# A change to a kernel

A Trainium2 kernel in Tile for eight cores. Each change is traced through the code before it is run; then its result is given, and at the end why.

## The reference

~~~python
import math
import jax, jax.numpy as jnp
from jax import lax
import numpy as np
D_MODEL = 2048
BATCH = 1
SEQ = 512
DEPTH = 1
CHUNK = 64
LEFT_CHUNKS = 8
BAND = LEFT_CHUNKS + 1
N_HEADS = 16
HEAD_DIM = 64
ATTN_WIDTH = N_HEADS * HEAD_DIM
MAX_REL = 128
POOL_WINDOWS = (2, 4, 8, 16)
N_POOL_GROUPS = len(POOL_WINDOWS)
POOL_WIDTH = D_MODEL // 2
POOL_GROUP = POOL_WIDTH // N_POOL_GROUPS
IN_WIDTH = 3 * ATTN_WIDTH + POOL_WIDTH + 2 * D_MODEL
D_FF = ((8 * D_MODEL + 3 * 256 - 1) // (3 * 256)) * 256
EPS = 1e-6
NEG_INF = -1e30
kernel_name = "hybrid_chunk_attn_pool_gated_block"
def rms_norm(x, g):
    xf = x.astype(jnp.float32)
    y = xf * lax.rsqrt(jnp.mean(xf * xf, axis=-1, keepdims=True) + EPS)
    return (y * g.astype(jnp.float32)).astype(x.dtype)
def chunked_rel_attention(q, k, v, rel_bias):
    B, S, _ = q.shape
    nc = S // CHUNK
    qc = q.reshape(B, nc, CHUNK, N_HEADS, HEAD_DIM)
    pad = ((0, 0), (LEFT_CHUNKS * CHUNK, 0), (0, 0))
    kp = jnp.pad(k, pad).reshape(B, nc + LEFT_CHUNKS, CHUNK, N_HEADS, HEAD_DIM)
    vp = jnp.pad(v, pad).reshape(B, nc + LEFT_CHUNKS, CHUNK, N_HEADS, HEAD_DIM)
    band_idx = jnp.arange(nc)[:, None] + jnp.arange(BAND)[None, :]
    kb = kp[:, band_idx].reshape(B, nc, BAND * CHUNK, N_HEADS, HEAD_DIM)
    vb = vp[:, band_idx].reshape(B, nc, BAND * CHUNK, N_HEADS, HEAD_DIM)
    scale = 1.0 / math.sqrt(HEAD_DIM)
    s = jnp.einsum('bnihd,bnjhd->bhnij', qc, kb).astype(jnp.float32) * scale
    i = jnp.arange(CHUNK)
    j = jnp.arange(BAND * CHUNK)
    dist = LEFT_CHUNKS * CHUNK + i[:, None] - j[None, :]
    rel_idx = jnp.clip(dist, -MAX_REL, MAX_REL) + MAX_REL
    bias = rel_bias.astype(jnp.float32)[:, rel_idx]
    key_pos = (jnp.arange(nc)[:, None] - LEFT_CHUNKS) * CHUNK + j[None, :]
    valid = key_pos >= 0
    s = s + bias[None, :, None]
    s = jnp.where(valid[None, None, :, None, :], s, NEG_INF)
    p = jax.nn.softmax(s, axis=-1).astype(v.dtype)
    o = jnp.einsum('bhnij,bnjhd->bnihd', p, vb)
    return o.reshape(B, S, ATTN_WIDTH)
def multiscale_pool(u, pool_w, pool_scale):
    B, S, _ = u.shape
    uf = u.astype(jnp.float32)
    cs = jnp.concatenate([jnp.zeros((B, 1, POOL_WIDTH), jnp.float32),
                          jnp.cumsum(uf, axis=1)], axis=1)
    t = jnp.arange(S)
    outs = []
    for g, w in enumerate(POOL_WINDOWS):
        sl = slice(g * POOL_GROUP, (g + 1) * POOL_GROUP)
        lo = jnp.maximum(t + 1 - w, 0)
        cnt = (t + 1 - lo).astype(jnp.float32)[None, :, None]
        mean = (cs[:, 1:, sl] - cs[:, lo, sl]) / cnt
        outs.append(mean - uf[..., sl])
    d = jnp.stack(outs, axis=2).astype(u.dtype)
    y = jnp.einsum('bsgc,gce->bsge', d, pool_w).reshape(B, S, POOL_WIDTH)
    return y * pool_scale
def swiglu(h, w_gate_up, w_down):
    gu = h @ w_gate_up
    gate, up = gu[..., :D_FF], gu[..., D_FF:]
    return (jax.nn.silu(gate) * up) @ w_down
def setup_float32(seed: int = 0) -> dict:
    key = jax.random.key(0)
    ks = jax.random.split(key, 16)
    f32 = jnp.float32
    def nrm(k, shape, fan_in):
        return jax.random.normal(k, shape, f32) * (fan_in ** -0.5)
    def gain(k, shape):
        return 1.0 + 0.02 * jax.random.normal(k, shape, f32)
    return {
        "x": jax.random.normal(ks[0], (BATCH, SEQ, D_MODEL), f32),
        "norm_mix": gain(ks[1], (DEPTH, D_MODEL)),
        "w_in": nrm(ks[2], (DEPTH, D_MODEL, IN_WIDTH), D_MODEL),
        "rel_bias": 0.1 * jax.random.normal(ks[3], (DEPTH, N_HEADS, 2 * MAX_REL + 1), f32),
        "pool_w": nrm(ks[4], (DEPTH, N_POOL_GROUPS, POOL_GROUP, POOL_GROUP), POOL_GROUP),
        "pool_scale": gain(ks[5], (DEPTH, POOL_WIDTH)),
        "w_branch_a": nrm(ks[6], (DEPTH, ATTN_WIDTH, D_MODEL), ATTN_WIDTH),
        "w_branch_b": nrm(ks[7], (DEPTH, POOL_WIDTH, D_MODEL), POOL_WIDTH),
        "w_out": nrm(ks[8], (DEPTH, D_MODEL, D_MODEL), D_MODEL),
        "norm_ffn": gain(ks[9], (DEPTH, D_MODEL)),
        "w_gate_up": nrm(ks[10], (DEPTH, D_MODEL, 2 * D_FF), D_MODEL),
        "w_down": nrm(ks[11], (DEPTH, D_FF, D_MODEL), D_FF),
        "norm_final": gain(ks[12], (D_MODEL,)),
    }
def reference_float32(x, norm_mix, w_in, rel_bias, pool_w, pool_scale, w_branch_a, w_branch_b,
              w_out, norm_ffn, w_gate_up, w_down, norm_final):
    a0 = 3 * ATTN_WIDTH
    a1 = a0 + POOL_WIDTH
    a2 = a1 + D_MODEL
    for l in range(DEPTH):
        h = rms_norm(x, norm_mix[l])
        z = h @ w_in[l]
        q = z[..., :ATTN_WIDTH]
        k = z[..., ATTN_WIDTH:2 * ATTN_WIDTH]
        v = z[..., 2 * ATTN_WIDTH:a0]
        u = z[..., a0:a1]
        gate_a = jax.nn.sigmoid(z[..., a1:a2])
        gate_b = jax.nn.sigmoid(z[..., a2:])
        y_a = chunked_rel_attention(q, k, v, rel_bias[l])
        y_b = multiscale_pool(u, pool_w[l], pool_scale[l])
        merged = gate_a * (y_a @ w_branch_a[l]) + gate_b * (y_b @ w_branch_b[l])
        x = x + merged @ w_out[l]
        x = x + swiglu(rms_norm(x, norm_ffn[l]), w_gate_up[l], w_down[l])
    return rms_norm(x, norm_final)
_drawn_inputs = setup_float32
def setup_float32(seed=0):
    import zlib
    import numpy as np
    out = dict(_drawn_inputs(seed))
    spreads = {}
    factors = {'norm_mix': 5.199,
     'rel_bias': 8.0,
     'pool_scale': 5.705,
     'norm_ffn': 14.193,
     'norm_final': 8.448}
    for name, (base, spread) in spreads.items():
        noise = np.random.default_rng([zlib.crc32(name.encode()), seed]).standard_normal(out[name].shape)
        drawn = base * np.exp(spread * noise) if base else spread * noise
        out[name] = __import__('jax').numpy.asarray(drawn.astype(out[name].dtype))
    for name, factor in factors.items():
        out[name] = (out[name] * factor).astype(out[name].dtype)
    return out
def setup_inputs():
    return {k: jnp.asarray(v).astype(jnp.bfloat16) for k, v in setup_float32(0).items()}
def reference(**inputs):
    out = reference_float32(**{k: v.astype(jnp.float32) for k, v in inputs.items()})
    return jax.tree.map(lambda v: v.astype(jnp.bfloat16), out)
~~~

## The kernel

This version passes the check below.

~~~python
import math
from contextlib import ExitStack
import ml_dtypes
import numpy as np
import concourse.bass as bass
import concourse.tile as tile
from concourse import mybir
BF = mybir.dt.bfloat16
F32 = mybir.dt.float32
ACT = mybir.ActivationFunctionType
ALU = mybir.AluOpType
AX = mybir.AxisListType
ALL = ("core_a", "core_b", "hbm")
GROUPS = [list(range(8))]
D = 2048
S = 512
FF = 5632
FFC = 704
EPS = 1e-6
def input_shard_spec():
    return {
        "w_branch_a": (None, None, ALL),
        "w_branch_b": (None, None, ALL),
        "w_out": (None, None, ALL),
        "w_down": (None, None, ALL),
    }
def _consts():
    ident = np.eye(128)
    cb = np.concatenate([np.fliplr(ident), 2.0 * ident, np.ones((128, 2))], axis=1).astype(ml_dtypes.bfloat16)
    band = np.zeros((4, 128, 3, 128), np.float32)
    for g, w in enumerate((2, 4, 8, 16)):
        for t in range(128):
            n = min(t + 1, w)
            for s in range(max(0, t + 1 - w), t + 1):
                band[g, s, 0, t] += 1.0 / n
                band[g, s, 1, t] += 1.0 / w
            band[g, t, 0, t] -= 1.0
            band[g, t, 1, t] -= 1.0
            for s in range(t + 1 - w, 0):
                band[g, 128 + s, 2, t] += 1.0 / w
    return cb, band.reshape(4 * 128, 384).astype(ml_dtypes.bfloat16)
def kernel(tc, ins, outs):
    nc = tc.nc
    cb_np, band_np = _consts()
    cb_d = nc.inline_tensor(cb_np, name="c_bf")
    band_d = nc.inline_tensor(band_np, name="c_band")
    x = ins["x"][0]
    w_in = ins["w_in"][0]
    rb = ins["rel_bias"][0]
    out = outs[0][0]
    pid = nc.partition_id(engines=[mybir.EngineType.SP])
    es = ExitStack()
    with es:
        cp = es.enter_context(tc.sbuf_pool(name="cp", bufs=1))
        wp = es.enter_context(tc.sbuf_pool(name="wp", bufs=1))
        rp = es.enter_context(tc.sbuf_pool(name="rp", bufs=1))
        sp = es.enter_context(tc.sbuf_pool(name="sp", bufs=2))
        ps = es.enter_context(tc.psum_pool(name="ps", bufs=1))
        def mm_ps(nm="mm"):
            return ps.tile([128, 512], F32, tag="mm", bufs=6, name=nm)
        def tr_ps(nm="tr"):
            return ps.tile([128, 1024], BF, tag="tr", bufs=2, name=nm)
        cb = cp.tile([128, 258], BF, name="cb")
        anti = cb[:, 0:128]
        ident2 = cb[:, 128:256]
        ones = cb[:, 256:257]
        ident_t = cp.tile([128, 128], BF, name="ident")
        ident = ident_t[:]
        nc.gpsimd.memset(ident, 1.0)
        nc.gpsimd.affine_select(out=ident, in_=ident, compare_op=ALU.is_equal, fill=0.0, base=0, pattern=[[-1, 128]],
                                channel_multiplier=1)
        wa = wp.tile([128, 8, 256], BF, name="wa")
        wc = wp.tile([128, 8, 256], BF, name="wc")
        wo = wp.tile([128, 16, 256], BF, name="wo")
        wgu = wp.tile([128, 16, 2 * FFC], BF, name="wgu")
        mall = [rp.tile([128, 8, 516], BF, name=f"mall{h}") for h in range(2)]
        xall = [rp.tile([128, 8, 516], BF, name=f"xall{h}") for h in range(2)]
        yall = xall
        ypay = [rp.tile([128, 512], BF, name=f"ypay{h}") for h in range(2)]
        mpay = [rp.tile([128, 512], BF, name=f"mpay{h}") for h in range(2)]
        xpay = [rp.tile([128, 516], BF, name=f"xpay{h}") for h in range(2)]
        Rb = cp.tile([128, 512], F32, name="Rb")
        R2b = cp.tile([128, 512], F32, name="R2b")
        rcol = cp.tile([128, 4], F32, name="rcol")
        tg = cp.tile([128, 2, 4, 256], BF, name="tg")
        x1 = [cp.tile([128, 2, 256], BF, name=f"x1_{h}") for h in range(2)]
        aT = [cp.tile([128, 6, 256], BF, name=f"aT{h}") for h in range(2)]
        gv = cp.tile([16, 128], BF, name="gv")
        gv2 = cp.tile([10, 128], BF, name="gv2")
        gT = cp.tile([128, 26], F32, name="gT")
        gfin = cp.tile([128, 256], BF, name="gfin")
        gmix, psc, gffn = gT[:, 0:16], gT[:, 16:24], gT[:, 24:26]
        mhalf = cp.tile([128, 2], F32, name="mhalf")
        nc.gpsimd.memset(mhalf[:], -0.5)
        warm = cp.tile([128, 512], BF, name="warm")
        nc.vector.memset(warm[:], 1.0)
        s1 = es.enter_context(ExitStack())
        s1p = s1.enter_context(tc.sbuf_pool(name="s1p", bufs=1))
        xT = s1p.tile([128, 16, 512], BF, name="xT")
        win = s1p.tile([128, 16, 1024], BF, name="win")
        qk = s1p.tile([128, 2, 512], BF, name="qk")
        vu = s1p.tile([128, 4, 256], BF, name="vu")
        han = s1p.tile([128, 2, 2, 128], BF, name="han")
        band = s1p.tile([128, 3, 128], BF, name="band")
        pwT = s1p.tile([128, 2, 1024], BF, name="pwT")
        xo = cp.tile([128, 4, 256], BF, name="xo")
        rbx = ypay[1][0:2, :]
        rfar = s1p.tile([2, 1], F32, name="rfar")
        sqj = wc[:].rearrange("p k n -> p (k n)")
        xr = [s1p.tile([128, 2048], BF, name=f"xr{t}", tag="xr", bufs=2) for t in range(4)]
        wb = s1p.tile([128, 8, 256], BF, name="wb", tag="xr", bufs=2)
        dp = es.enter_context(tc.tile_pool(name="dp", bufs=1, space=bass.MemoryType.DRAM))
        rbd = dp.tile([2, 512], BF, name="rbd")
        ld = nc.sync.dma_start
        lda = nc.scalar.dma_start
        def wcols(k0, n, ks=slice(0, 16)):
            return w_in[128 * ks.start:128 * ks.stop, bass.ds(pid * n + k0, n)].rearrange("(k p) n -> p k n", p=128)
        def loads():
            lda(out=gv[:], in_=ins["norm_mix"][0].rearrange("(k p) -> k p", p=128))
            for c in (0, 1024):
                ld(out=xr[0][:, c:c + 1024], in_=x[0:128, c:c + 1024])
            ld(out=xr[1][:], in_=x[128:256, :])
            ld(out=rbx[:, 0:257], in_=rb[bass.ds(pid * 2, 2), :])
            for k in range(0, 16, 4):
                ld(out=win[:, k:k + 4, 512:768], in_=wcols(4096, 256, slice(k, k + 4)))
            nc.vector.tensor_copy(rfar[:], rbx[:, 256:257])
            nc.vector.tensor_scalar(rbx[:, 0:257], rbx[:, 0:257], rfar[:], 8.0, op0=ALU.subtract, op1=ALU.mult)
            nc.vector.memset(rbx[:, 257:512], 0.0)
            ld(out=win[:, :, 768:1024], in_=wcols(6144, 256))
            ld(out=rbd[:], in_=rbx)
            ld(out=win[:, :, 0:128], in_=wcols(0, 128))
            ld(out=cb[:], in_=cb_d[:, :])
            src = rbd[0:1, 1:129]
            for h in range(2):
                ld(out=han[:, h], in_=bass.AP(tensor=src.tensor, offset=src.offset + 512 * h, ap=[[1, 128], [128, 2], [1, 128]]))
            ld(out=win[:, :, 128:256], in_=wcols(1024, 128))
            nc.sync.dma_start_transpose(out=xT[:, :, 256:512], in_=x[256:512, :])
            for n, c0 in enumerate((2048, 3072)):
                ld(out=win[:, :, 256 + n * 128:384 + n * 128], in_=wcols(c0, 128))
            nc.sync.dma_start_transpose(out=pwT[:], in_=ins["pool_w"][0].rearrange("g c e -> (g c) e"))
            ld(out=xr[2][:], in_=x[256:384, :])
            ld(out=xr[3][:], in_=x[384:512, :])
            ld(out=gv2[0:8, :], in_=ins["pool_scale"][0].rearrange("(k p) -> k p", p=128))
            ld(out=gv2[8:10, :], in_=ins["norm_ffn"][0, bass.ds(pid * 256, 256)].rearrange("(k p) -> k p", p=128))
            ld(out=band[:], in_=band_d[bass.ds((pid // 2) * 128, 128), :].rearrange("p (a t) -> p a t", a=3))
            ld(out=wa[:], in_=ins["w_branch_a"][0].rearrange("(k p) n -> p k n", p=128))
            ld(out=wb[:], in_=ins["w_branch_b"][0].rearrange("(k p) n -> p k n", p=128))
        wguv = ins["w_gate_up"][0]
        def load_gu(pieces):
            for c0, f0, w, k0, k1 in pieces:
                nc.gpsimd.memset(wgu[0:1, k0:k0 + 1, c0:c0 + 1], 0.0)
            for c0, f0, w, k0, k1 in pieces:
                ld(out=wgu[:, k0:k1, c0:c0 + w],
                   in_=wguv[k0 * 128:k1 * 128, bass.ds(pid * FFC + f0, w)].rearrange("(k p) n -> p k n", p=128))
        GA = [(0, 0, 704, k, k + 4) for k in range(0, 16, 4)]
        UP = [(768, FF, 640, k, k + 4) for k in range(0, 16, 4)]
        UL = [(704, FF + 640, 64, 0, 16)]
        mm = nc.tensor.matmul
        def rstd(dst, ss):
            nc.vector.tensor_scalar(dst, ss, 1.0 / D, EPS, op0=ALU.mult, op1=ALU.add)
            nc.gpsimd.tensor_tensor(dst, dst, mhalf[:, 0:dst.shape[-1]], ALU.pow)
        def rows_rep(cols):
            rxs = []
            for c in cols:
                hi = sp.tile([128, 128], BF, name="rxh", bufs=4)
                lo = sp.tile([128, 128], BF, name="rxl", bufs=4)
                nc.vector.tensor_copy(hi[:], c.to_broadcast([128, 128]))
                nc.vector.tensor_tensor(lo[:], c.to_broadcast([128, 128]), hi[:], ALU.subtract)
                rxs.append((hi, lo))
            return rxs
        def rows_bcast(dst, rxs):
            p = mm_ps("rbc")
            for i, (hi, lo) in enumerate(rxs):
                for n, rx in enumerate((hi, lo)):
                    mm(p[:, 128 * i:128 * (i + 1)], lhsT=rx[:], rhs=ident, start=(n == 0), stop=(n == 1))
            nc.vector.tensor_copy(dst, p[:, 0:256])
        def bc3(ap2, n):
            return ap2.unsqueeze(1).to_broadcast([128, n, ap2.shape[-1]])
        def warmup():
            p = mm_ps("warm")
            for _ in range(7):
                mm(p[:], lhsT=warm[:, 0:128], rhs=warm[:], start=True, stop=True)
        def gains(c0, gv):
            n = gv.shape[0]
            p = tr_ps("gtr")
            nc.tensor.transpose(p[:, 0:n], gv[:], ident[0:n, 0:n])
            nc.vector.tensor_copy(gT[:, c0:c0 + n], p[:, 0:n])
        def xpose(t, on_act):
            for b in range(2):
                p = ps.tile([128, 1024], BF, tag="mm", bufs=6, name="xtr")
                for j in range(8):
                    k = 8 * b + j
                    nc.tensor.transpose(p[:, 128 * j:128 * (j + 1)], xr[t][:, 128 * k:128 * (k + 1)], ident)
                if b in on_act:
                    for j in range(8):
                        k = 8 * b + j
                        nc.scalar.activation(xT[:, k, 128 * t:128 * (t + 1)], p[:, 128 * j:128 * j + 128], ACT.Copy,
                                             scale=gmix[:, k:k + 1])
                else:
                    for j in (0, 4):
                        k = 8 * b + j
                        g = gmix[:, k:k + 4].unsqueeze(2).to_broadcast([128, 4, 128])
                        nc.vector.tensor_tensor(xT[:, k:k + 4, 128 * t:128 * (t + 1)],
                                                p[:, 128 * j:128 * j + 512].rearrange("p (k t) -> p k t", k=4), g, ALU.mult)
        def xstat(t):
            ss = sp.tile([128, 1], F32, name="ss")
            if t == 3:
                nc.vector.scalar_tensor_tensor(sqj, xr[t][:], 1.0, xr[t][:], op0=ALU.mult, op1=ALU.mult, accum_out=ss[:])
            else:
                nc.scalar.activation(sqj, xr[t][:], ACT.Square, accum_out=ss[:])
            rstd(rcol[:, t:t + 1], ss[:])
        def rb_half(hf):
            rows_bcast(Rb[:, 256 * hf:256 * hf + 256], rows_rep([rcol[:, 2 * hf + i:2 * hf + i + 1] for i in range(2)]))
        def proj(p, hf, c0, m, ks=range(16)):
            tk = slice(256 * hf, 256 * hf + 256)
            for k in ks:
                mm(p[:, 256 * m:256 * m + 256], lhsT=win[:, k, c0 + 128 * m:c0 + 128 * m + 128], rhs=xT[:, k, tk],
                   start=(k == 0), stop=(k == 15))
        def qk_evac(p, hf):
            tk = slice(256 * hf, 256 * hf + 256)
            nc.vector.tensor_tensor(qk[:, :, tk], p[:].rearrange("p (m t) -> p m t", m=2), bc3(Rb[:, tk], 2), ALU.mult)
        def vu_mm(t):
            p = mm_ps("vup")
            for k in range(16):
                mm(p[:, 0:256], lhsT=xT[:, k, 128 * t:128 * t + 128], rhs=win[:, k, 256:512], start=(k == 0), stop=(k == 15))
            nc.scalar.activation(vu[:, t, :], p[:, 0:256], ACT.Copy, scale=rcol[:, t:t + 1])
        def gates_evac(p, hf, ab):
            tk = slice(256 * hf, 256 * hf + 256)
            z = sp.tile([128, 2, 256], F32, name="zg", tag="zf")
            nc.vector.tensor_tensor(z[:], p[:].rearrange("p (m t) -> p m t", m=2), bc3(Rb[:, tk], 2), ALU.mult)
            nc.scalar.activation(tg[:, hf, 2 * ab:2 * ab + 2, :], z[:], ACT.Tanh, scale=0.5)
        def gates(hf, ab):
            p = mm_ps("gp")
            for m in range(2):
                proj(p, hf, 512 + 256 * ab, m)
            gates_evac(p, hf, ab)
        Ps, PTs = {}, {}
        def scores(t):
            P = Ps[t] = s1p.tile([128, 2, 512], BF, name="P", bufs=2)
            nk = 128 * (t + 1)
            sps = []
            for h in range(2):
                s = mm_ps("sp")
                sps.append(s)
                hp = slice(64 * h, 64 * h + 64)
                mm(s[:, 0:nk], lhsT=qk[hp, 0, 128 * t:128 * t + 128], rhs=qk[hp, 1, 0:nk], start=True, stop=False)
            for h in range(2):
                s = sps[h]
                if t >= 1:
                    mm(s[:, nk - 256:nk - 128], lhsT=han[:, h, 1, :], rhs=anti, start=False, stop=False)
                mm(s[:, nk - 128:nk], lhsT=han[:, h, 0, :], rhs=anti, start=False, stop=True)
                mx = sp.tile([128, 1], F32, name="mx")
                nc.vector.tensor_reduce(mx[:], s[:, 0:nk], AX.X, ALU.max)
                nb = sp.tile([128, 1], F32, name="nb")
                nc.vector.tensor_scalar(nb[:], mx[:], -0.125, None, op0=ALU.mult)
                sm = sp.tile([128, 1], F32, name="sm")
                nc.scalar.activation(P[:, h, 0:nk], s[:, 0:nk], ACT.Exp, bias=nb[:], scale=0.125, accum_out=sm[:])
                rs = sp.tile([128, 1], F32, name="rs")
                nc.vector.reciprocal(rs[:], sm[:])
                nc.vector.tensor_scalar(P[:, h, 0:nk], P[:, h, 0:nk], rs[:], None, op0=ALU.mult)
        def ptrans(t):
            P = Ps[t]
            nk = 128 * (t + 1)
            pt = tr_ps("ptr")
            for h in range(2):
                for j in range(t + 1):
                    nc.tensor.transpose(pt[:, 512 * h + 128 * j:512 * h + 128 * j + 128], P[:, h, 128 * j:128 * j + 128], ident)
            PT = PTs[t] = s1p.tile([128, 2, 512], BF, name="PT", bufs=2)
            nc.vector.tensor_copy(PT[:, :, 0:nk], pt[:].rearrange("p (h k) -> p h k", h=2)[:, :, 0:nk])
        def pv(yp, t):
            PT = PTs[t]
            c0 = 128 * (t % 2)
            for h in range(2):
                for j in range(t + 1):
                    mm(yp[64 * h:64 * h + 64, c0:c0 + 128], lhsT=vu[:, j, 64 * h:64 * h + 64],
                       rhs=PT[:, h, 128 * j:128 * j + 128], start=(j == 0), stop=(j == t))
            mm(yp[:, 256 + c0:256 + c0 + 128], lhsT=vu[:, t, 128:256], rhs=band[:, 0 if t == 0 else 1, :],
               start=True, stop=(t == 0))
            if t >= 1:
                mm(yp[:, 256 + c0:256 + c0 + 128], lhsT=vu[:, t - 1, 128:256], rhs=band[:, 2, :], start=False, stop=True)
        def y_evac(yp, hf):
            nc.scalar.activation(ypay[hf][:], yp[:], ACT.Copy)
        def fold_scale():
            for k in range(8):
                nc.vector.tensor_scalar(wb[:, k, :], wb[:, k, :], psc[:, k:k + 1], None, op0=ALU.mult)
        def gain_half(hf):
            tk = slice(256 * hf, 256 * hf + 256)
            for k in range(16):
                nc.vector.tensor_scalar(xT[:, k, tk], xT[:, k, tk], gmix[:, k:k + 1], None, op0=ALU.mult)
        def fold_mm(g):
            p = mm_ps("wcp")
            for a in range(2):
                for e in range(2):
                    mm(p[:, 256 * a:256 * a + 256], lhsT=pwT[:, e, 256 * g + 128 * a:256 * g + 128 * a + 128],
                       rhs=wb[:, 2 * g + e, :], start=(e == 0), stop=(e == 1))
            nc.scalar.activation(wc[:, 2 * g:2 * g + 2, :], p[:].rearrange("p (a n) -> p a n", a=2), ACT.Copy)
        def merge(hf):
            pa, pb = mm_ps("pa"), mm_ps("pb")
            for m in range(2):
                for k in range(8):
                    mm(pa[:, 256 * m:256 * m + 256], lhsT=wa[:, k, 128 * m:128 * m + 128],
                       rhs=yall[hf][:, k, 0:256], start=(k == 0), stop=(k == 7))
                for k in range(8):
                    mm(pb[:, 256 * m:256 * m + 256], lhsT=wc[:, k, 128 * m:128 * m + 128],
                       rhs=yall[hf][:, k, 256:512], start=(k == 0), stop=(k == 7))
                c = slice(256 * m, 256 * m + 256)
                t1 = sp.tile([128, 256], F32, name="t1", tag="zf")
                t2 = sp.tile([128, 256], F32, name="t2", tag="zf")
                nc.vector.scalar_tensor_tensor(t1[:], tg[:, hf, m, :], 1.0, pa[:, c], op0=ALU.add, op1=ALU.mult)
                nc.vector.scalar_tensor_tensor(t2[:], tg[:, hf, 2 + m, :], 1.0, pb[:, c], op0=ALU.add, op1=ALU.mult)
                nc.vector.tensor_tensor(mpay[hf][:, c], t1[:], t2[:], ALU.add)
        def wout(hf):
            sq = sp.tile([128, 2, 256], BF, name="sq1", bufs=1)
            for m in range(2):
                p = mm_ps("op")
                c = slice(256 * m, 256 * m + 256)
                for k in range(16):
                    mm(p[:, 0:256], lhsT=wo[:, k, 128 * m:128 * m + 128],
                       rhs=mall[hf][:, k // 2, 256 * (k % 2):256 * (k % 2) + 256], start=(k == 0), stop=False)
                for i in range(2):
                    mm(p[:, 128 * i:128 * i + 128], lhsT=xo[:, 2 * hf + i, 128 * m:128 * m + 128], rhs=ident2,
                       start=False, stop=(i == 1))
                nc.scalar.activation(sq[:, m, :], p[:, 0:256], ACT.Square, scale=0.5)
                nc.vector.tensor_scalar(xpay[hf][:, c], p[:, 0:256], 0.5, gffn[:, m:m + 1], op0=ALU.mult, op1=ALU.mult)
                nc.vector.tensor_scalar(x1[hf][:, m, :], p[:, 0:256], 0.5, None, op0=ALU.mult)
            return sq
        def x_stats(hf, sq):
            p = mm_ps("ssp")
            for i in range(2):
                for m in range(2):
                    mm(p[:, i:i + 1], lhsT=sq[:, m, 128 * i:128 * i + 128], rhs=ones, start=(m == 0), stop=(m == 1))
            nc.vector.tensor_copy(xpay[hf][:, 512:514], p[:, 0:2])
            nc.vector.tensor_tensor(xpay[hf][:, 514:516], p[:, 0:2], xpay[hf][:, 512:514], ALU.subtract)
        def ffn_rows(hf):
            ss = sp.tile([128, 2], F32, name="ss2")
            nc.vector.tensor_reduce(ss[:], xall[hf][:, :, 512:516].rearrange("p r (l t) -> p t r l", l=2), AX.XY, ALU.add)
            r2 = sp.tile([128, 2], F32, name="r2")
            rstd(r2[:], ss[:])
            return rows_rep([r2[:, i:i + 1] for i in range(2)])
        def ffn_bcast(hf, r2):
            rows_bcast(R2b[:, 256 * hf:256 * hf + 256], r2)
        def gu_mm(hf, p, c, c0):
            for k in range(16):
                mm(p[:, c:c + 256], lhsT=wgu[:, k, c0:c0 + 128], rhs=xall[hf][:, k // 2, 256 * (k % 2):256 * (k % 2) + 256],
                   start=(k == 0), stop=(k == 15))
        def gu_last_mm(hf):
            p = mm_ps("gup")
            gu_mm(hf, p, 0, 640)
            return p
        def gu_last_evac(hf, p):
            tk = slice(256 * hf, 256 * hf + 256)
            z = sp.tile([128, 256], F32, name="zf5", tag="zf")
            nc.vector.tensor_tensor(z[:], p[:, 0:256], R2b[:, tk], ALU.mult)
            s = sp.tile([128, 256], F32, name="sf5", tag="sf")
            nc.scalar.activation(s[64:128, :], z[0:64, :], ACT.Silu)
            nc.vector.tensor_tensor(aT[hf][64:128, 5, :], s[64:128, :], z[64:128, :], ALU.mult)
        def gu_tile_mm(hf, j):
            p = mm_ps("gup")
            for gu in range(2):
                gu_mm(hf, p, 256 * gu, gu * 768 + 128 * j)
            return p
        def gu_tile_evac(hf, j, p):
            tk = slice(256 * hf, 256 * hf + 256)
            z = sp.tile([128, 2, 256], F32, name="zf")
            nc.vector.tensor_tensor(z[:], p[:].rearrange("p (m t) -> p m t", m=2), bc3(R2b[:, tk], 2), ALU.mult)
            s = sp.tile([128, 256], F32, name="sf")
            nc.scalar.activation(s[:], z[:, 0, :], ACT.Silu)
            nc.vector.tensor_tensor(aT[hf][:, j, :], s[:], z[:, 1, :], ALU.mult)
        def gu_tile(hf, j):
            gu_tile_evac(hf, j, gu_tile_mm(hf, j))
        MAN = {mybir.EngineType.PE, mybir.EngineType.Pool, mybir.EngineType.Activation, mybir.EngineType.SP}
        with tc.manual_schedule(engines=MAN):
            loads()
            warmup()
            gains(0, gv)
            xpose(0, (1,))
            xpose(1, (1,))
            xstat(0)
            xstat(1)
            ga = [mm_ps("gp") for m in range(2)]
            for k in (0, 8):
                for m in range(2):
                    proj(ga[m], 0, 512, m, range(k, k + 8))
            p = mm_ps("gp")
            for m in range(2):
                proj(p, 0, 768, m)
            rb_half(0)
            for m in range(2):
                z = sp.tile([128, 256], F32, name="zg0", tag="zf")
                nc.vector.tensor_tensor(z[:], ga[m][:, 256 * m:256 * m + 256], Rb[:, 0:256], ALU.mult)
                nc.scalar.activation(tg[:, 0, m, :], z[:], ACT.Tanh, scale=0.5)
            gates_evac(p, 0, 1)
            for h in range(2):
                nc.vector.memset(han[0:64, h, 0, 0:64], -1e30)
            p = mm_ps("qkp")
            for m in range(2):
                proj(p, 0, 0, m)
            qk_evac(p, 0)
            gain_half(1)
            scores(0)
            scores(1)
            pqk = mm_ps("qkp")
            for m in range(2):
                proj(pqk, 1, 0, m)
        with tc.collective(replica_groups=GROUPS, sems=6,
                           shared_outs=[b[:] for b in (*mall, *xall)]) as cc:
            def bcast(i, dst, src, whole):
                inc = cc.remote_dma_broadcast_einops(dst, src, remote_sem=cc.sems[i], repeat="R p f -> S p R f")
                cc.wait_inc(cc.sems[i], inc, acquire=[whole])
            with tc.manual_schedule(engines=MAN):
                vu_mm(0)
                ptrans(0)
                ptrans(1)
                vu_mm(1)
                yp = mm_ps("yp")
                pv(yp, 0)
                pv(yp, 1)
                y_evac(yp, 0)
                xstat(2)
                xstat(3)
                bcast(0, yall[0][:, :, 0:512], ypay[0][:], yall[0][:])
                nc.gpsimd.memset(wo[0:1, 0:1, 0:1], 0.0)
                ld(out=wo[:], in_=ins["w_out"][0].rearrange("(k p) n -> p k n", p=128))
                ld(out=xo[:], in_=x[:, bass.ds(pid * 256, 256)].rearrange("(t p) n -> p t n", p=128))
                load_gu(UL + GA)
                vu_mm(2)
                rb_half(1)
                qk_evac(pqk, 1)
                gains(16, gv2)
                fold_scale()
                vu_mm(3)
                scores(2)
                for g in range(4):
                    fold_mm(g)
                scores(3)
                merge(0)
                bcast(2, mall[0][:, :, 0:512], mpay[0][:], mall[0][:])
                ptrans(2)
                ptrans(3)
                p = mm_ps("gp")
                proj(p, 1, 512, 0)
                yp = mm_ps("yp")
                pv(yp, 2)
                pv(yp, 3)
                y_evac(yp, 1)
                bcast(1, yall[1][:, :, 0:512], ypay[1][:], yall[1][:])
                load_gu(UP[:3])
                ld(out=gfin[:], in_=ins["norm_final"][bass.ds(pid * 256, 256)].unsqueeze(0).to_broadcast([128, 256]))
                proj(p, 1, 512, 1)
                gates_evac(p, 1, 0)
                sq = wout(0)
                p = mm_ps("gp")
                proj(p, 1, 768, 0)
                x_stats(0, sq)
                bcast(4, xall[0][:], xpay[0][:], xall[0][:])
                load_gu(UP[3:])
                proj(p, 1, 768, 1)
                gates_evac(p, 1, 1)
                merge(1)
                bcast(3, mall[1][:, :, 0:512], mpay[1][:], mall[1][:])
                s1.close()
                s2p = es.enter_context(tc.sbuf_pool(name="s2p", bufs=1, reuse_waits="tile"))
                wdn = s2p.tile([128, 44, 256], BF, name="wdn")
                actall = [s2p.tile([128, 8, 1280], BF, name=f"actall{h}") for h in range(2)]
                hx = [s2p.tile([128, 8, 256], BF, name=f"hx{h}") for h in range(2)]
                xfp = [s2p.tile([128, 258], BF, name=f"xfp{t}") for t in range(4)]
                xf = [mall[t // 2][:, :, 258 * (t % 2):258 * (t % 2) + 258] for t in range(4)]
                nc.gpsimd.memset(wdn[0:1, 0:41:8, 0:1], 0.0)
                nc.gpsimd.memset(wdn[64:65, 40:41, 0:1], 0.0)
                wdv = ins["w_down"][0]
                wd5 = wdv.rearrange("(c r) n -> r c n", c=8)
                for j in range(5):
                    ld(out=wdn[:, 8 * j:8 * j + 8, :], in_=wd5[128 * j:128 * j + 128, :, :])
                for e in range(2):
                    ld(out=wdn[64 * e:64 * e + 64, 40:44, :], in_=wd5[640:704, e::2, :])
                r2 = ffn_rows(0)
                pl = gu_last_mm(0)
                p = gu_tile_mm(0, 0)
                ffn_bcast(0, r2)
                gu_last_evac(0, pl)
                gu_tile_evac(0, 0, p)
                sq = wout(1)
                gu_tile(0, 1)
                x_stats(1, sq)
                bcast(5, xall[1][:], xpay[1][:], xall[1][:])
        def down_mm(t, c0, w):
            hf, i = t // 2, t % 2
            p = mm_ps("dn")
            tk = slice(128 * i, 128 * i + 128)
            for j in range(6):
                for c in range(8 if j < 5 else 4):
                    if j < 5:
                        lt = actall[hf][:, c, 256 * j + 128 * i:256 * j + 128 * i + 128]
                    else:
                        lt = hx[hf][:, 2 * c, tk]
                    mm(p[:, 0:w], lhsT=lt, rhs=wdn[:, 8 * j + c, c0:c0 + w], start=(j == 0 and c == 0), stop=(j == 5 and c == 3))
                if j == 0:
                    for m in range(w // 128):
                        mm(p[:, 128 * m:128 * m + 128], lhsT=x1[hf][:, c0 // 128 + m, tk], rhs=ident, start=False, stop=False)
            return p
        def down_evac(t, p, c0, w):
            ss = sp.tile([128, 1], F32, name="ssf", bufs=3)
            x2 = sp.tile([128, 256], F32, name="x2")
            sj = sp.tile([128, 256], BF, name="sqf")
            nc.vector.tensor_copy(x2[:, 0:w], p[:, 0:w])
            nc.vector.scalar_tensor_tensor(sj[:, 0:w], x2[:, 0:w], 1.0 / D, x2[:, 0:w], op0=ALU.mult, op1=ALU.mult, accum_out=ss[:])
            nc.vector.tensor_tensor(xfp[t][:, c0:c0 + w], x2[:, 0:w], gfin[:, c0:c0 + w], ALU.mult)
            return ss
        def down_stats(t, ss, more=0.0):
            tot = sp.tile([128, 1], F32, name="ssh")
            nc.vector.tensor_scalar(xfp[t][:, 256:257], ss[:], EPS / 8, more, op0=ALU.add, op1=ALU.add)
            nc.vector.tensor_scalar(tot[:], ss[:], EPS / 8, more, op0=ALU.add, op1=ALU.add)
            nc.vector.tensor_tensor(xfp[t][:, 257:258], tot[:], xfp[t][:, 256:257], ALU.subtract)
        with tc.collective(replica_groups=GROUPS, sems=8,
                           shared_outs=[b[:] for b in (*actall, *hx, *mall)]) as cc:
            def send_act(hf, i):
                return cc.remote_dma_broadcast_einops(actall[hf][:, :, 512 * i:min(512 * i + 512, 1280)],
                                                      aT[hf][:, 2 * i:min(2 * i + 2, 5), :].rearrange("p j t -> p (j t)"),
                                                      remote_sem=cc.sems[hf], repeat="R p f -> S p R f")
            def send_last(hf):
                inc = cc.remote_dma_broadcast_einops(hx[hf][0:64, :, :], aT[hf][64:128, 5, :], remote_sem=cc.sems[2 + hf],
                                                     repeat="R p f -> S p R f")
                cc.wait_inc(cc.sems[2 + hf], inc, acquire=[hx[hf][:]])
                ld(out=hx[hf][64:128, 0::2, :], in_=hx[hf][0:64, 1::2, :])
            def send(t, c0, c1, acc=0):
                inc = cc.remote_dma_broadcast_einops(xf[t][:, :, c0:c1], xfp[t][:, c0:c1], remote_sem=cc.sems[4 + t],
                                                     repeat="R p f -> S p R f")
                if c1 == 258:
                    cc.wait_inc(cc.sems[4 + t], inc + acc, acquire=[xf[t]])
                return inc
            def finish(t):
                r = sp.tile([128, 1], F32, name="rf")
                nc.vector.tensor_reduce(r[:], xf[t][:, :, 256:258], AX.XY, ALU.add)
                nc.gpsimd.tensor_tensor(r[:], r[:], mhalf[:, 0:1], ALU.pow)
                o = xall[t % 2][:].rearrange("p r n -> p (r n)")[:, 2048 * (t // 2):2048 * (t // 2) + 2048]
                for h in range(2):
                    oh = o[:, 1024 * h:1024 * h + 1024]
                    nc.vector.tensor_scalar(oh.rearrange("p (r n) -> p r n", r=4), xf[t][:, 4 * h:4 * h + 4, 0:256], r[:], None, op0=ALU.mult)
                    (nc.sync if h == 0 else nc.scalar).dma_start(out=out[128 * t:128 * t + 128, 1024 * h:1024 * h + 1024], in_=oh)
            with tc.manual_schedule(engines=MAN):
                send_last(0)
                inc = send_act(0, 0)
                for j in (2, 3):
                    gu_tile(0, j)
                r2 = ffn_rows(1)
                inc += send_act(0, 1)
                gu_tile(0, 4)
                inc += send_act(0, 2)
                cc.wait_inc(cc.sems[0], inc, acquire=[actall[0][:]])
                pl = gu_last_mm(1)
                ffn_bcast(1, r2)
                gu_last_evac(1, pl)
                send_last(1)
                inc = 0
                for i in range(3):
                    for j in range(2 * i, min(2 * i + 2, 5)):
                        gu_tile(1, j)
                    inc += send_act(1, i)
                cc.wait_inc(cc.sems[1], inc, acquire=[actall[1][:]])
            with tc.manual_schedule(engines={mybir.EngineType.PE, mybir.EngineType.Pool, mybir.EngineType.DVE,
                                             mybir.EngineType.Activation}):
                for t in range(3):
                    p = down_mm(t, 0, 256)
                    ss = down_evac(t, p, 0, 256)
                    down_stats(t, ss)
                    send(t, 0, 258)
                    if t > 0:
                        finish(t - 1)
                p = down_mm(3, 0, 128)
                ssa = down_evac(3, p, 0, 128)
                inc = send(3, 0, 128)
                finish(2)
                p = down_mm(3, 128, 128)
                ssb = down_evac(3, p, 128, 128)
                down_stats(3, ssb, ssa[:])
                send(3, 128, 258, inc)
                finish(3)
~~~

## The check

Each version is built for the chip and then run in the instruction-level simulator with its race detector on. The run must end, and the outputs must be finite and agree with the reference within bounds. A version can fail by a data race, a semaphore race, a deadlock, NaN or inf, wrong values, a read of memory that it has not written, or a refusal by the build. The simulator fills memory that was never written with NaN and refuses most reads of bytes that still belong to an earlier tile. Tile gives a tile its slot at its first write; tiles of one tag take their slots in the order in which the code first writes them, while other ready work may be reordered; a deadlock over slots is found when the kernel is built.

## Change 1, to the kernel above

~~~diff
--- before.py
+++ after.py
@@ -205,7 +205,8 @@
         def xstat(t):
             ss = sp.tile([128, 1], F32, name="ss")
             if t == 3:
-                nc.vector.scalar_tensor_tensor(sqj, xr[t][:], 1.0, xr[t][:], op0=ALU.mult, op1=ALU.mult, accum_out=ss[:])
+                xv = xr[t][:].rearrange("p (a b) -> p a b", a=2)
+                nc.vector.scalar_tensor_tensor(wgu[:, 0:2, 0:1024], xv, 1.0, xv, op0=ALU.mult, op1=ALU.mult, accum_out=ss[:])
             else:
                 nc.scalar.activation(sqj, xr[t][:], ACT.Square, accum_out=ss[:])
             rstd(rcol[:, t:t + 1], ss[:])
@@ -295,20 +296,17 @@
                        rhs=wb[:, 2 * g + e, :], start=(e == 0), stop=(e == 1))
             nc.scalar.activation(wc[:, 2 * g:2 * g + 2, :], p[:].rearrange("p (a n) -> p a n", a=2), ACT.Copy)
         def merge(hf):
-            pa, pb = mm_ps("pa"), mm_ps("pb")
-            for m in range(2):
+            for m in range(2):
+                pa, pb = mm_ps("pa"), mm_ps("pb")
                 for k in range(8):
-                    mm(pa[:, 256 * m:256 * m + 256], lhsT=wa[:, k, 128 * m:128 * m + 128],
-                       rhs=yall[hf][:, k, 0:256], start=(k == 0), stop=(k == 7))
+                    mm(pa[:, 0:256], lhsT=wa[:, k, 128 * m:128 * m + 128], rhs=yall[hf][:, k, 0:256], start=(k == 0), stop=(k == 7))
                 for k in range(8):
-                    mm(pb[:, 256 * m:256 * m + 256], lhsT=wc[:, k, 128 * m:128 * m + 128],
-                       rhs=yall[hf][:, k, 256:512], start=(k == 0), stop=(k == 7))
-                c = slice(256 * m, 256 * m + 256)
+                    mm(pb[:, 0:256], lhsT=wc[:, k, 128 * m:128 * m + 128], rhs=yall[hf][:, k, 256:512], start=(k == 0), stop=(k == 7))
                 t1 = sp.tile([128, 256], F32, name="t1", tag="zf")
                 t2 = sp.tile([128, 256], F32, name="t2", tag="zf")
-                nc.vector.scalar_tensor_tensor(t1[:], tg[:, hf, m, :], 1.0, pa[:, c], op0=ALU.add, op1=ALU.mult)
-                nc.vector.scalar_tensor_tensor(t2[:], tg[:, hf, 2 + m, :], 1.0, pb[:, c], op0=ALU.add, op1=ALU.mult)
-                nc.vector.tensor_tensor(mpay[hf][:, c], t1[:], t2[:], ALU.add)
+                nc.vector.scalar_tensor_tensor(t1[:], tg[:, hf, m, :], 1.0, pa[:, 0:256], op0=ALU.add, op1=ALU.mult)
+                nc.vector.scalar_tensor_tensor(t2[:], tg[:, hf, 2 + m, :], 1.0, pb[:, 0:256], op0=ALU.add, op1=ALU.mult)
+                nc.vector.tensor_tensor(mpay[hf][:, 256 * m:256 * m + 256], t1[:], t2[:], ALU.add)
         def wout(hf):
             sq = sp.tile([128, 2, 256], BF, name="sq1", bufs=1)
             for m in range(2):
@@ -416,22 +414,22 @@
                 pv(yp, 0)
                 pv(yp, 1)
                 y_evac(yp, 0)
-                xstat(2)
-                xstat(3)
                 bcast(0, yall[0][:, :, 0:512], ypay[0][:], yall[0][:])
                 nc.gpsimd.memset(wo[0:1, 0:1, 0:1], 0.0)
                 ld(out=wo[:], in_=ins["w_out"][0].rearrange("(k p) n -> p k n", p=128))
                 ld(out=xo[:], in_=x[:, bass.ds(pid * 256, 256)].rearrange("(t p) n -> p t n", p=128))
                 load_gu(UL + GA)
+                xstat(2)
+                xstat(3)
                 vu_mm(2)
+                vu_mm(3)
                 rb_half(1)
                 qk_evac(pqk, 1)
                 gains(16, gv2)
                 fold_scale()
-                vu_mm(3)
-                scores(2)
                 for g in range(4):
                     fold_mm(g)
+                scores(2)
                 scores(3)
                 merge(0)
                 bcast(2, mall[0][:, :, 0:512], mpay[0][:], mall[0][:])
~~~

### Trace

1. The diff in order.
 - Hunk 1, `xstat`: for `t == 3` the discarded square goes to `wgu[:, 0:2, 0:1024]` instead of `sqj` (a view of `wc`), with `xr[3]` viewed as [128, 2, 1024]. `accum_out` and `rstd` stay.
 - Hunk 2, `merge`: `pa, pb` are taken once per `m`, each using columns 0:256. Tag "mm", six slots.
 - Hunk 3, block order: `xstat(2)` and `xstat(3)` move from before `bcast(0, ...)` to after `load_gu(UL + GA)`. `vu_mm(3)` moves before `rb_half(1)`. `scores(2)` moves after the `fold_mm` loop.

2. Operands of hunk 1. The output is 2 × 1024 bf16 per partition inside `wgu` [128, 16, 1408], so columns 0:1024 are in bounds. Input and output both have shape [128, 2, 1024]. Both lie in SBUF and start at partition 0, and the accumulator is [128, 1] F32 as before. The sum covers the same 2048 elements, so `rcol[:, 3]` gets the right value.

3. Who else writes `wgu[:, 0:2, 0:1024]`, and when? `UL = [(704, FF + 640, 64, 0, 16)]` loads columns 704:768 for k 0:16. `GA` has four pieces: (0,0,704,0,4), (0,0,704,4,8), (0,0,704,8,12) and (0,0,704,12,16), which load columns 0:704. `UP` loads columns 768:1408, with its first piece at k 0:4. The scratch therefore covers `GA`'s and `UL`'s k = 0 and 1 over columns 0:768, and `UP`'s k = 0 and 1 over columns 768:1024.

4. Which comes last? The new text reads `load_gu(UL + GA)`, then `xstat(2)`, then `xstat(3)`. The tile is the same one, so dependency tracking sees write-after-write: first the memsets, then the `ld(out=wgu[:, k0:k1, c0:c0 + w], ...)` transfers, then the Vector write. The Vector engine is outside `MAN`, but reordering must still respect that dependency. The square thus lands after the weights on every schedule, and no race arises from it.

5. Are columns 0:768 loaded again? The later calls are `load_gu(UP[:3])` and `load_gu(UP[3:])`. The first piece of `UP` rewrites columns 768:1408 for k 0:4, which repairs 768:1024. Its memset touches only column 768. No printed line reloads columns 0:768 for k = 0 and 1, so those bytes stay x² of tokens 384 to 511.

6. Who reads them? `gu_mm` uses `lhsT=wgu[:, k, c0:c0 + 128]` for k from 0 to 15.
 - `gu_tile_mm(0, 0)`, gate half: c0 = 0, so k = 0 and 1 are damaged, k = 2 to 15 good.
 - A middle trip, j = 2: c0 = 256, damaged the same way. The last, j = 4: c0 = 512:640, likewise.
 - `gu_last_mm`: c0 = 640:768, which holds gate 640:704 and up 640:704, all damaged for k = 0 and 1.
 - The up half of j = 0 to 4 starts at 768 and is good after `UP`.

7. How large is the error? `w_gate_up` entries have spread 2048^-0.5, about 0.022. The replacements are squares of unit normals, mean about 1. They fill 256 of the 2048 contraction rows. The clean gate has spread near 14 because `norm_ffn` is scaled by 14.193. The damaged part adds about sqrt(256 × 3) × 14, near 390. The gate is swamped on all eight cores and for all tokens. Silu of numbers this size stays finite with either sign, and the products stay far inside bf16's range.

8. Could moving `xstat` deadlock the "xr" slots? Tag "xr" has two: `xr[0]`, `xr[1]`, `xr[2]`, `xr[3]`, then `wb`. `ld(out=wb[:], ...)` on SP waits for `xr[2]` to be released, and its reader is the `Square` of `xstat(2)` on ScalarE. That needs `xr[2]`, loaded earlier on SP, and `sqj`. Neither waits on a transfer behind `wb`. `xstat(3)` does wait for `GA`, which is written after `wb`, but `wb` can take the slot of `xr[2]` without `xstat(3)`. Even if SP keeps the written order, the chain SP `wb` → `GA` → `xstat(3)` is acyclic.

9. Does the Pool `pow` now behind `bcast(0, ...)` close a cycle across cores? The send needs `ypay[0]` from `y_evac(yp, 0)`, which uses tokens 0 to 255 and `rcol[:, 0:2]`. No core needs `xstat(2)` or `xstat(3)` to send it, so whichever engine holds the wait, it can be met. The memsets of `wgu` wait for nothing later either.

10. `vu_mm(3)` before `rb_half(1)`: the live "mm" tiles are `pqk`, two `vup` and `rbc`, four of six. The evacuations wait for `rcol[:, 2]` and `rcol[:, 3]`, while `rb_half(1)` needs the same columns. `qk_evac(pqk, 1)` still precedes `scores(2)`, which reads `qk`. `fold_mm` overwrites `wc` after the tracked `Square` into `sqj`; `merge(0)` reads it later.

11. `merge` per `m`: `pa` and `pb` in separate banks, each group started by its own `start`, evacuated by the Vector lines at 0:256. Two pairs need four slots. The PSUM page of the Trainium skill says a start flag clears bits over a whole bank; here each bank holds one group, so nothing is lost. `mpay` columns are unchanged.

12. Weighing: the slot, order and `merge` questions close. The overwritten gate weights are certain on every schedule, since tracked order itself puts the square last. Numbers should be finite and grossly off, so the forecast is wrong values at the comparison.

Verdict before the run: it gives wrong values (chance of passing: 3 in 100).

### Result

The version gave wrong values.

~~~text
AssertionError: relative error 1.383641e+00 > 2e-2
assert 1.3836412810632694 < 0.02
~~~

## Trying a fix

Steps 4 to 6 found it: the relative error 1.383641 against the bound 2e-2 is the gate product over squares left in `wgu[:, 0:2, 0:768]`. A repair has to put `xstat(3)` before `load_gu(UL + GA)`, still behind `bcast(0, ...)`, so that later loads replace every scratch byte.

~~~diff
--- before.py
+++ after.py
@@ -419,7 +419,7 @@
                 ld(out=wo[:], in_=ins["w_out"][0].rearrange("(k p) n -> p k n", p=128))
                 ld(out=xo[:], in_=x[:, bass.ds(pid * 256, 256)].rearrange("(t p) n -> p t n", p=128))
-                load_gu(UL + GA)
                 xstat(2)
                 xstat(3)
+                load_gu(UL + GA)
                 vu_mm(2)
                 vu_mm(3)
~~~

The square is now the first write of `wgu`; `UL` and `GA` replace columns 0:768 and `UP[:3]` replaces 768:1024, each ordered behind it. New is that the Pool memsets and SP loads wait for the Vector square of `xr[3]`. That tile is loaded earlier on SP, and its slot comes from `xr[1]`, already read, so no cycle appears. A second value fault hidden by this one is the small risk left. Chance of passing: 93 in 100.

The patched version passed the check.

The run confirms that the patch cures the fault; the patched version was not run on a chip. It gives up only the place of `xstat` behind `load_gu(UL + GA)`; the memsets and loads of `load_gu(UL + GA)` whose bytes the square touches now wait for it, where in change 1 the square waited for them. "A repair has to put `xstat(3)` before" is too strong: writing the square to `sqj` again would also do. "The gate product" leaves out columns 704:768, which hold up 640:704.

## Why change 1 failed

The last ordered write to a byte is what its readers get. The rule follows from the code: tracked order keeps a later write to `wgu` behind the transfers, so no race is reported. A chip would compute with the same wrong weights (not run). Before the change the square was safe because `sqj` lies in `wc`, which `fold_mm` rewrites before `merge` reads it.

The trace in hindsight. The forecast was right. Steps 4 and 5 decided it, and they hold. The estimate of step 7 recounts to sqrt(256 × 3) × 14, about 388, so "near 390" holds as an estimate; the message gives only the final relative error and does not measure it. The trace named no second fault, and none showed. The patched version keeps the per-`m` `merge`, the early `vu_mm(3)` and `xstat` behind `bcast(0, ...)`, so its pass settles steps 9 to 11 for the simulator only. It turns round the order of `GA` and `xstat(3)` that step 8 weighed, so for that order the failing run, which ended and reached the comparison, is the evidence against a deadlock.

To carry over. When a discarded result is parked in a weight buffer, or its block is moved past that buffer's loads, list which columns are loaded before and after it and confirm that every scratch byte is rewritten before its first real read.
